# A change to a kernel

A Trainium2 kernel in raw Bass. Each change is traced through the code before it is run; then its result is given, and at the end why.

## The inputs

From the reference program:

~~~python
D_MODEL = 2048
BATCH = 1
SEQ = 256
DEPTH = 1
DEC_BATCH = 8
DEC_SEQ = 1
PAST_LEN = 2048
PAGE_SIZE = 128
CONV_WIDTH = D_MODEL // 2
RET_WIDTH = D_MODEL - CONV_WIDTH
RET_HEADS = 8
RET_HEAD_DIM = RET_WIDTH // RET_HEADS
CONV_K = 3
RET_CHUNK = 128
ROPE_BASE = 10000.0
IN_WIDTH = 3 * CONV_WIDTH + 4 * RET_WIDTH
PEER_HEADS = 8
PEER_NKEYS = 128
PEER_N = PEER_NKEYS * PEER_NKEYS
PEER_QDIM = 256
PEER_HALF = PEER_QDIM // 2
PEER_TOPK = 16
PEER_TOKEN_BLOCK = 128
EPS = 1e-6
GN_EPS = 1e-5
kernel_name = "hymba_conv_retention_peer_step"
_drawn_inputs = setup_inputs
def setup_inputs(seed: int = 0) -> dict:
    key = jax.random.key(seed)
    ks = jax.random.split(key, 16)
    f32 = jnp.float32
    nrm = lambda k, s, sc: jax.random.normal(k, s, f32) * sc
    return {
        'x_prompt': nrm(ks[0], (BATCH, SEQ, D_MODEL), 1.0),
        'x_sample': nrm(ks[1], (DEC_BATCH, DEC_SEQ, D_MODEL), 1.0),
        'state_conv': nrm(ks[2], (DEPTH, DEC_BATCH, CONV_K - 1, CONV_WIDTH), 1.0),
        'state_ret': nrm(ks[3], (DEPTH, DEC_BATCH, RET_HEADS, RET_HEAD_DIM, RET_HEAD_DIM), 1.0),
        'norm_mix_g': 1.0 + nrm(ks[4], (DEPTH, D_MODEL), 0.02),
        'w_in': nrm(ks[5], (DEPTH, D_MODEL, IN_WIDTH), D_MODEL ** -0.5),
        'conv_w': nrm(ks[6], (DEPTH, CONV_K, CONV_WIDTH), CONV_K ** -0.5),
        'ret_gn_g': 1.0 + nrm(ks[7], (DEPTH, RET_WIDTH), 0.02),
        'ret_gn_b': nrm(ks[8], (DEPTH, RET_WIDTH), 0.02),
        'w_out': nrm(ks[9], (DEPTH, D_MODEL, D_MODEL), D_MODEL ** -0.5),
        'norm_ffn_g': 1.0 + nrm(ks[10], (DEPTH, D_MODEL), 0.02),
        'peer_w_q': nrm(ks[11], (DEPTH, D_MODEL, PEER_HEADS * PEER_QDIM), D_MODEL ** -0.5),
        'peer_sub_keys': nrm(ks[12], (DEPTH, PEER_HEADS, 2, PEER_NKEYS, PEER_HALF), PEER_HALF ** -0.5),
        'peer_u': nrm(ks[13], (DEPTH, PEER_N, D_MODEL), D_MODEL ** -0.5),
        'peer_v': nrm(ks[14], (DEPTH, PEER_N, D_MODEL), PEER_HEADS ** -0.5),
        'norm_final_g': 1.0 + nrm(ks[15], (D_MODEL,), 0.02),
    }
def setup_inputs(seed=0):
    import zlib
    import numpy as np
    out = dict(_drawn_inputs(seed))
    spreads = {}
    factors = {'ret_gn_g': 11.877, 'ret_gn_b': 12.096, 'norm_final_g': 20.664, 'norm_ffn_g': 12.939}
    for name, (base, spread) in spreads.items():
        noise = np.random.default_rng([zlib.crc32(name.encode()), seed]).standard_normal(out[name].shape)
        drawn = base * np.exp(spread * noise) if base else spread * noise
        out[name] = __import__('jax').numpy.asarray(drawn.astype(out[name].dtype))
    for name, factor in factors.items():
        out[name] = (out[name] * factor).astype(out[name].dtype)
    return out
~~~

## The kernel

This version passes the check below. Parts that the changes do not touch are left out, as marked.

~~~python
from contextlib import ExitStack, contextmanager
import numpy as np
import concourse.bass as bass
from concourse import mybir
F32 = mybir.dt.float32
F32R = mybir.dt.float32r
U32 = mybir.dt.uint32
BF16 = mybir.dt.bfloat16
ALU = mybir.AluOpType
ACT = mybir.ActivationFunctionType
AX = mybir.AxisListType
P = 128
D = 2048
NPROMPT, NSAMPLE = 256, 8
T = NPROMPT + NSAMPLE
# ... lines 16 to 26 left out
BANKS = 4
# ... lines 28 to 123 left out
    decay = np.where(diff[None] >= 0, np.exp(np.maximum(diff, 0)[None] * log_g[:, None, None]), 0.0)
    put("decay", decay.transpose(1, 0, 2).reshape(P, -1))
    put("xi", np.exp((i[None, :] + 1.0) * log_g[:, None]).reshape(1, -1))
    put("zeta", np.exp((P - 1.0 - i[:, None]) * log_g[None, :]))
    put("gchunk", np.exp(P * log_g)[None])
    put("gone", np.exp(log_g)[None])
    put("diag", np.eye(P)[:, :NSAMPLE])
    at, n = CONSTS["diag"]
    c[0:STACK, at:at + n] = np.tile(np.eye(NSAMPLE), (STACK // NSAMPLE, 1))
    put("rows", ROW_STARTS + [0] + ROW_LENGTHS[:-1])
    return c
class Chain:
    def __init__(self, eng, sem):
        self.eng, self.sem, self.base, self.k = eng, sem, 0, 0
    def did(self, ins):
        ins.then_inc(self.sem, 1)
        self.k += 1
    def wait(self):
        self.eng.wait_ge(self.sem, self.base + self.k)
    @contextmanager
    def fori(self, lo, hi, per):
        base, k = self.base, self.k
        with self.eng.Fori(lo, hi) as i:
            self.base, self.k = base + k + (i - lo) * per, 0
            yield i
            assert self.k == per, f"{self.k} chained instructions in the loop's body, not {per}"
        self.base, self.k = base, k + (hi - lo) * per
def build(nc, halves, xT, conv_state, ret_state, norm_mix, conv_w, gn_g, gn_b, norm_ffn, keysT, norm_fin,
          consts, out_yT, out_conv, out_pret, out_sret):
    with ExitStack() as ctx:
        def sb(name, shape, dt=F32, scope=ctx):
            return scope.enter_context(nc.sbuf_tensor(name, shape, dt))
        def sem(name):
            return ctx.enter_context(nc.semaphore(name))
        raw = sb("raw", [P, RING, HALF, P])
        whi = sb("whi", [P, RING, HALF, P], F32R)
        wlo = sb("wlo", [P, RING, HALF, P], F32R)
        xhi = sb("xhi", [P, CH, T], F32R)
        xlo = sb("xlo", [P, CH, T], F32R)
        acc = sb("acc", [P, CH, T])
        keep = sb("keep", [P, KEEP])
        gains = sb("gains", [P, 3, CH])
        stats = sb("stats", [P, 3, T])
        meansq, rstd, newton = stats[:, 0], stats[:, 1], stats[:, 2]
        total = newton
        i1T = sb("i1T", [P, T, 2], BF16)
        i2T = sb("i2T", [P, T, 2], BF16)
        gate_parts = stats[:].rearrange("p a t -> p (a t)").bitcast(BF16)\
            .rearrange("p (n t d) -> p n t d", n=PARTS, d=2)
        iota16 = sb("iota16", [P, NK], BF16)
        pair = sb("pair", [P, 2, T])
        warm = sb("warm", [P, 4])
        r_tok = sb("r_tok", [P, 3])
        mix = ExitStack()
        xghi = sb("xghi", [P, CH, T], F32R, mix)
        xglo = sb("xglo", [P, CH, T], F32R, mix)
        tables = sb("tables", [P, NCONST - KEEP], F32, mix)
        vT = sb("vT", [P, T], F32, mix)
        kT = sb("kT", [P, T], F32, mix)
        qT = sb("qT", [P, T], F32, mix)
        swapped = sb("swapped", [P, T], F32, mix)
        rot = sb("rot", [P, T], F32, mix)
        v_tok = sb("v_tok", [P, 2, P], F32, mix)
        k_tok = sb("k_tok", [P, 2, P], F32, mix)
        v_parts = sb("v_parts", [P, 2, 2, NSAMPLE], F32R, mix)
        k_parts = sb("k_parts", [P, 2, 2, NSAMPLE], F32R, mix)
        vs_tok = sb("vs_tok", [STACK, P], F32, mix)
        ks_tok = sb("ks_tok", [STACK, P], F32R, mix)
        v_diag = sb("v_diag", [STACK, NSAMPLE, P], F32R, mix)
        scored = sb("scored", [P, 2, P], F32, mix)
        qx = sb("qx", [P, P], F32, mix)
        state1 = sb("state1", [P, P], F32, mix)
        state2 = sb("state2", [P, P], F32, mix)
        s_old = sb("s_old", [P, NSAMPLE, P], F32, mix)
        s_new = sb("s_new", [P, NSAMPLE, P], F32, mix)
        s_parts = sb("s_parts", [P, PARTS, NSAMPLE, P], BF16, mix)
        s_rest = sb("s_rest", [P, NSAMPLE, P], F32, mix)
        q_parts = sb("q_parts", [P, NSAMPLE, PARTS], BF16, mix)
        q_rest = sb("q_rest", [P, NSAMPLE], F32, mix)
        oT = sb("oT", [P, T], F32, mix)
        dev = sb("dev", [P, T], F32, mix)
        gnorm = sb("gnorm", [P, T], F32, mix)
        silu = sb("silu", [P, T], F32, mix)
        gn = sb("gn", [P, 2, HEADS], F32, mix)
        cw = sb("cw", [P, HEADS, 3], F32, mix)
        hcs = sb("hcs", [P, T], F32, mix)
        up = sb("up", [P, 2 + NPROMPT], F32, mix)
        us = sb("us", [P, 3, NSAMPLE], F32, mix)
        sconv = sb("sconv", [P, HEADS, 2, NSAMPLE], F32, mix)
        conv_out = sb("conv_out", [P, HEADS, 2 + 2 * NSAMPLE], F32, mix)
        yv = sb("yv", [P, T], F32, mix)
        rx = sb("rx", [P, T], F32, mix)
        rx2 = sb("rx2", [P, T], F32, mix)
        squares = sb("squares", [P, SQ_RING, T], F32, mix)
        mix.close()
        hid = sb("hid", [P, (LEAD + 1) * GROUP, T])
        here = hid[:, LEAD_TILES:].rearrange("p a t -> p (a t)").rearrange("p (i b k t) -> p i b k t", i=2, b=BLOCKS, k=QUAD)
        scope = ExitStack()
        route_mem = sb("route_mem", [P, ROUTE], F32, scope)
        scope.close()
        wexp_hi = sb("wexp_hi", [P, GROUP, T], F32R)
        wexp_lo = sb("wexp_lo", [P, GROUP, T], F32R)
        onehot1 = sb("onehot1", [P, GB, SPAN], BF16)
        gated1 = sb("gated1", [P, 2, PARTS, GB, SPAN], BF16)
        onehot2 = sb("onehot2", [P, 2, GB, P], BF16)
        assert SPAN * STAGED * GB <= GROUP * T
        stages = [sb("stage", [P, SPAN, STAGED * GB])[:],
                  route_mem[:, 0:SPAN * STAGED * GB].rearrange("p (k t) -> p k t", k=SPAN)]
        gates = nc.dram_tensor("gates", (2 * QUADS, P, BLOCKS, QUAD, STAGED * GB), F32).ap()
        def carver(region):
            at = [0]
            def carve(*shape):
                n = int(np.prod(shape))
                at[0] += n
                assert at[0] <= ROUTE
                names = " ".join("abcd"[:len(shape)])
                return region[:, at[0] - n:at[0]].rearrange(f"p ({names}) -> p {names}",
                                                            **dict(zip("abcd", shape)))
            return carve
        carve = carver(hid[:, ROUTE_AT:].rearrange("p a t -> p (a t)"))
        keys_sb = carve(SETS, NK)
        qs = carve(2, T)
        sc = carve(2, 2, NK)
        sc2 = carve(2, NK)
        best4 = carve(2, 4, TOPK)
        idx4 = carve(2, 4, TOPK).bitcast(U32)
        sval = carve(2, HEADS, 2, TOPK)
        sidx = carve(2, HEADS, 2, TOPK)
        cand1 = carve(2, NCAND)
        cand2 = carve(2, NCAND)
        pval = carve(2, TOPK)
        ppos = carve(2, TOPK).bitcast(U32)
        idle = carve(1)
        rows_sb = carve(2, TOPK)
        samp = carve(HEADS, 2, NK)
        packed = carve(2, NK)
        packed2 = carve(2, NK)
        pshift = carve(3, HEADS, TOPK)
        pexp = carve(3, HEADS, TOPK)
        carve = carver(route_mem[:])
        cand = carve(2, HEADS, NCAND)
        places = carve(2, HEADS, TOPK)
        rows16 = carve(TOPK).bitcast(BF16).rearrange("p (n a) -> p n a", n=2)
        marks = carve(SETS * TOPK * TOPK // 2).bitcast(BF16)
        marked = carve(SETS * TOPK * TOPK // 2).bitcast(BF16)
        twin = carve(SETS * TOPK).bitcast(BF16).rearrange("p (m d) -> p m d", d=2)
        row_of = carve(SETS, TOPK)
        keys1 = carve(SETS * TOPK // 2).bitcast(BF16)
        keys2 = carve(SETS * TOPK // 2).bitcast(BF16)
        pkval = carve(2, TOPK)
        pkidx = carve(2, TOPK).bitcast(U32)
        pkids = carve(2, 1, TOPK)
        pkcand = carve(NCAND)
        pkcand2 = carve(NCAND)
        pkpicks = carve(3, TOPK)
        pkbest = pkpicks[:, 0]
        pkpos = carve(TOPK).bitcast(U32)
        pkplaces = carve(1, TOPK)
        picks = carve(3, 3, HEADS, TOPK)
        pickv, pick1, pick2 = (picks[:, n] for n in range(3))
        pgate = carve(3, HEADS, TOPK)
        ptotal = carve(3, HEADS)
        precip = carve(3, HEADS)
        gate_rest = carve(1, T)
        bank = [ctx.enter_context(nc.psum_tensor(f"bank{b}", [P, 512], F32)) for b in range(8)]
        ones, ident, iota = (keep[:, CONSTS[n][0]:sum(CONSTS[n])] for n in ("ones", "ident", "iota"))
# ... lines 290 to 296 left out
        bank_free = [sem(f"bank_free{b}") for b in range(BANKS)]
# ... lines 298 to 306 left out
        silu_done = sem("silu_done")
# ... lines 308 to 340 left out
        y_ready = sem("y_ready")
# ... lines 342 to 366 left out
        dve_step = sem("dve_step")
        block = ctx.enter_context(nc.Block())
        def steps_of(h):
            if not isinstance(h, int):
# ... lines 371 to 374 left out
        def loads_tiles(h):
            return not isinstance(h, int) or h <= HEADS
# ... lines 377 to 391 left out
        def u_tile(g):
            return W_U0 if isinstance(g, int) and g == 0 else W_MAIN + (g - 1) * TILES_ROUND
        def v_tile(g):
            last = isinstance(g, int) and g == GROUPS - 1
# ... lines 396 to 441 left out
        def _(pool):
# ... lines 443 to 462 left out
            pool.wait_ge(y_ready, 2 * HEADS)
# ... lines 464 to 490 left out
        def _(act):
            def hi_half(r, off):
                s = off % RING
                act.wait_ge(raw_full[s], 16 * (r + off // RING + 1))
                if not (isinstance(r, int) and RING * r + off < RING):
                    act.wait_ge(half_used, RING * r + off - (RING - 1))
                nc.scalar.copy(whi[:, s], raw[:, s]).then_inc(hi_done, 1)
            def ahead(r, k):
                hi_half(r, 2 * k + 2)
                hi_half(r, 2 * k + 3)
            def tile_done(r, k):
                act.wait_ge(half_used, RING * r + 2 * k + 2)
            def squares_of(c, n, src):
                if not (isinstance(n, int) and n < CH + 2):
                    act.wait_ge(sq_used, n - 1)
                nc.scalar.activation(pair[:, c % 2], src, ACT.Square).then_inc(sq_ready, 1)
            def root(n):
                act.wait_ge(ms_ready, n - 1)
                nc.scalar.activation(rstd, meansq, ACT.Abs_reciprocal_sqrt).then_inc(root_ready, 1)
            def root_of_sum(n):
                act.wait_ge(sum_done, n)
                nc.scalar.activation(rstd, bank[7][:, 0:T], ACT.Abs_reciprocal_sqrt, scale=1.0 / D)\
                    .then_inc(root_ready, 1)
            def load_root(n):
                nc.scalar.activation(warm[:, n + 1:n + 2], warm[:, 0:1], ACT.Abs_reciprocal_sqrt)
            def state_parts(p):
                for sem_, of, need, done in ((snew_ready, s_new, 0, s_part1), (s_rest1, s_rest, 1, s_part2)):
                    for t in range(2):
                        act.wait_ge(sem_, 2 * p + t + 1)
                        some = slice(4 * t, 4 * t + 4)
                        nc.scalar.copy(s_parts[:, need, some], of[:, some]).then_inc(done, 1)
            def swap(k):
                nc.scalar.copy(swapped[0:64], bank[k][64:128, 0:T])
                nc.scalar.copy(swapped[64:128], bank[k][0:64, 0:T]).then_inc(swap_ready, 1)
            def times_gains(i, c):
                nc.scalar.activation(xghi[:, c, :], acc[:, c, :], ACT.Identity, scale=gains[:, i, c:c + 1])\
                    .then_inc(xh_ready, 1)
            act.wait_ge(warm_set, 1)
            load_root(0)
            act.wait_ge(gain_in, 16)
            for c in range(CH):
                if c % 4 == 0:
                    act.wait_ge(x_in[c // 4], 16)
                times_gains(0, c)
                if c == 3:
                    hi_half(0, 0)
                if c == 11:
                    hi_half(0, 1)
            def first_squares():
                hi_half(0, 2)
                hi_half(0, 3)
                for c in range(CH):
                    if c >= SQ_RING + 2:
                        act.wait_ge(sq_used, c - SQ_RING + 1)
                    place = squares[:, c % SQ_RING] if c > 1 else pair[:, c]
                    nc.scalar.activation(place, acc[:, c, :], ACT.Square).then_inc(sq_ready, 1)
                    if c == HALF - 1:
                        hi_half(0, 4)
                for off in (5, 6):
                    hi_half(0, off)
                root_of_sum(1)
                hi_half(0, 7)
                ahead(0, 3)
            def head(h):
                r, first = h * 2, isinstance(h, int) and h == 0
                tiles, att, norm = steps_of(h)
                if first:
                    first_squares()
                elif loads_tiles(h):
                    ahead(r, 0)
                if att:
                    act.wait_ge(turned, h)
                    nc.scalar.copy(v_tok[:], bank[4][:, 0:2 * P].rearrange("p (c e) -> p c e", c=2))
                    nc.scalar.copy(vs_tok[:], bank[4][0:STACK, 2 * P:3 * P]).then_inc(tok_ready, 1)
                if norm:
                    root(h)
                if loads_tiles(h) and not first:
                    ahead(r, 1)
                if att:
                    act.wait_ge(st_done, h)
                    nc.scalar.copy(state1[:], bank[7][:, 0:P]).then_inc(s1_ready, 1)
                    state_parts(h - 1)
                if tiles:
                    tile_done(r, 1)
                    if not first:
                        act.wait_ge(rot_ready, h * 2)
                    swap(1)
                if loads_tiles(h) and not first:
                    ahead(r, 2)
                if att:
                    act.wait_ge(o_done, h)
                    nc.scalar.copy(oT[:, 0:NPROMPT], bank[6][:, 0:NPROMPT]).then_inc(o_ready, 1)
                    act.wait_ge(bank_free[3], h)
                    nc.scalar.activation(silu[:], silu[:], ACT.Silu).then_inc(silu_done, 1)
                if tiles:
                    tile_done(r, 2)
                    act.wait_ge(rot_ready, h * 2 + 1)
                    swap(2)
                if loads_tiles(h) and not first:
                    ahead(r, 3)
                if att:
                    act.wait_ge(dev_ready, h)
                    nc.scalar.activation(gnorm[:], dev[:], ACT.Square).then_inc(dsq_ready, 1)
            for h in range(2):
                head(h)
            with act.Fori(2, HEADS) as h:
                head(h)
            for h in range(HEADS, HEADS + 2):
                head(h)
            load_root(1)
            r0 = W_CONV // 2
            for k in range(BANKS, T_CONV):
                ahead(r0, k)
            r0 = W_OUT // 2
            for c in range(CH):
                ahead(r0, c)
                act.wait_ge(x1_ready, c + 1)
                squares_of(c, CH + c, acc[:, c, :])
                times_gains(1, c)
            samp_sets = samp.rearrange("p h c k -> p (h c) k")
            def scores_out(j, b):
                act.wait_ge(sc_done, j + 1)
                if not isinstance(j, int) or j >= 2:
                    act.wait_ge(top_done, j - 1)
                if isinstance(j, int) and j == 0:
                    act.wait_ge(r_tok_ready, 1)
                for t in range(2):
                    nc.scalar.activation(sc[:, b, t], bank[4 + b][:, t * NK:(t + 1) * NK], ACT.Identity,
                                         scale=r_tok[:, t:t + 1])
                nc.scalar.activation(samp_sets[0:NSAMPLE, bass.ds(j, 1)],
                                     bank[4 + b][0:NSAMPLE, 2 * NK:3 * NK].unsqueeze(1), ACT.Identity,
                                     scale=r_tok[0:NSAMPLE, 2:3]).then_inc(sc_ready, 1)
            r0 = W_Q // 2
            act.wait_ge(keys_in, 32)
            def query_tiles(i):
                for k in range(4):
                    ahead(r0 + i * 2, k)
                    first = isinstance(i, int) and i == 0
                    if first and k == 0:
                        root_of_sum(2)
                    tile_done(r0 + i * 2, k)
                    if not (first and k < 2):
                        act.wait_ge(sc_done, i * 4 + k - 1)
                    nc.scalar.copy(qs[:, k % 2], bank[k][:, 0:T]).then_inc(q_ready, 1)
                    if not (first and k == 0):
                        scores_out(i * 4 + k - 1, (k - 1) % 2)
                    act.wait_ge(x2_ready, i * 4 + k + 1)
                    nc.scalar.copy(xhi[:, bass.ds(i * 4 + k, 1), :], pair[:, k % 2].unsqueeze(1)).then_inc(x2h_ready, 1)
            query_tiles(0)
            with act.Fori(1, SETS // 4) as i:
                query_tiles(i)
            scores_out(SETS - 1, (SETS - 1) % 2)
            def gelu_out(r, k, g):
                tile_done(r, k)
                b = k % BANKS
                nc.scalar.activation(hid[:, slot_of(g, k)], bank[b][:, 0:T].unsqueeze(1), ACT.Gelu)\
                    .then_inc(bank_free[b], 1)
            def stage_out(n):
                act.wait_ge(gb_used, n + 1)
                b, t0 = n // STAGED, n % STAGED * GB
                i = stage_of(b)
                if t0 == 0 and stored_of(b, i):
                    act.wait_ge(gates_stored[i], 16 * stored_of(b, i))
                nc.scalar.copy(stages[i][:, :, t0:t0 + GB], bank[4 + n % 2][:].rearrange("p (t a) -> p a t", t=GB))\
                    .then_inc(gb_out, 1)
            def fetch_gates(g, i):
                wait_gates(act, g // (GROUPS // 2))
                act.dma_start(here[:, i], gates[2 * g + i]).then_inc(gates_in[i], 16)
            for n in range(LEAD_TILES):
                r, k = C_LEAD // 2, n
                ahead(r, k)
                if n == EXP_AT:
                    act.wait_ge(gate_shift, 1)
                    nc.scalar.activation(pexp[:, 0:2], pshift[:, 0:2], ACT.Exp)
                    nc.scalar.activation(pexp[0:NSAMPLE, 2], pshift[0:NSAMPLE, 2], ACT.Exp).then_inc(gate_exp, 1)
                for m in LEAD_BATCHES.get(n - 1, ()):
                    stage_out(m)
# ... lines 668 to 680 left out
            def rounds(g):
                r = C_MAIN // 2 + g * (TILES_ROUND // 2)
                for k in range(TILES_ROUND):
                    ahead(r, k)
# ... lines 685 to 693 left out
            def v_round(g, buf):
                r = C_TAIL // 2 + (g - MIXED) * (GROUP // 2)
                for k in range(GROUP):
                    ahead(r, k)
# ... lines 698 to 705 left out
            for c in range(CH):
                if c % 2 == 0 and c // 2 < GROUP - 1:
                    ahead(r, c // 2)
                act.wait_ge(bank_free[c % BANKS],
# ... lines 710 to 715 left out
        def _(pe):
# ... lines 717 to 726 left out
            def out_free(o4, off):
                if o4 is None or isinstance(o4, int) and BANKS * o4 + off < BANKS:
                    return
                pe.wait_ge(bank_free[off % BANKS], o4 + off // BANKS)
# ... lines 731 to 754 left out
            def turn(p):
                pe.wait_ge(bank_free[0], p + 1)
# ... lines 757 to 769 left out
            def states(p):
                if not (isinstance(p, int) and p == 0):
# ... lines 772 to 800 left out
            def head(h):
                r, first = h * 2, isinstance(h, int) and h == 0
                tiles, att, _ = steps_of(h)
                for k, part in enumerate((turn, states, outputs, mean)):
                    if att:
                        part(h - 1)
                    if tiles:
                        tile(r, k, h, k, xghi, xglo, norm_waits(0) if first and k == 0 else ({}, {}),
                             (lambda: sum_over_partitions(1)) if first and k == 2 else None)
                    elif loads_tiles(h):
                        tile(W_CONV // 2, k, W_CONV // BANKS, k, xghi, xglo)
                if att:
# ... lines 813 to 820 left out
            def out_tiles(i):
                first = isinstance(i, int) and i == 0
                for k in range(4):
                    w = ({}, {})
                    if first and k == 0:
                        w = tuple({c: [(y_ready, y_turn(s * HALF + c) + 1)] for c in range(HALF)} for s in range(2))
                    if not first:
                        pe.wait_ge(x1_ready, i * 4 + k - 3)
                    tile(W_OUT // 2 + i * 2, k, FREED_U0 if first else None, k, xhi, xlo, w)
# ... lines 830 to 832 left out
            def score(j, b):
                pe.wait_ge(q_ready, j + 1)
                if not isinstance(j, int) or j >= 2:
# ... lines 836 to 840 left out
            def query_tiles(i):
                first = isinstance(i, int) and i == 0
                for k in range(4):
                    w = norm_waits(CH // 2) if first and k == 0 else ({}, {})
                    if first:
# ... lines 846 to 852 left out
                    if first and k == 0:
                        sum_over_partitions(2)
                    else:
                        if first and k == 1:
# ... lines 857 to 869 left out
            def batch(n, e):
                pe.wait_ge(gb_ready, n + 1)
                if not (isinstance(n, int) and n < 2):
# ... lines 873 to 935 left out
        def _(dve):
# ... lines 937 to 943 left out
            def ahead(r, k):
                lo_half(r, 2 * k + 2)
                lo_half(r, 2 * k + 3)
            def tile_done(r, k):
                dve.wait_ge(half_used, RING * r + 2 * k + 2)
            def mean_square(scale, eps, src, need):
                for s_, n_ in need:
                    dve.wait_ge(s_, n_)
                v.tensor_scalar(meansq, src, scale, eps, ALU.mult, ALU.add).then_inc(ms_ready, 1)
            def reciprocal_root(n, out=rstd, mean=meansq, scale=1.0):
                dve.wait_ge(root_ready, n)
                ch.did(v.scalar_tensor_tensor(out=newton, in0=rstd, scalar=-0.5 * scale, in1=mean, op0=ALU.mult, op1=ALU.mult))
                ch.wait()
                ch.did(v.tensor_tensor(newton, newton, rstd, ALU.mult))
                ch.wait()
                ch.did(v.scalar_tensor_tensor(out=out, in0=newton, scalar=1.5, in1=rstd, op0=ALU.add, op1=ALU.mult))
                ch.wait()
            def times_gains_low(i, c):
                dve.wait_ge(xh_ready, i * CH + c + 1)
                ins = v.scalar_tensor_tensor(out=xglo[:, c, :], in0=acc[:, c, :], scalar=gains[:, i, c:c + 1],
                                             in1=xghi[:, c, :].bitcast(F32), op0=ALU.mult, op1=ALU.subtract)
# ... lines 965 to 979 left out
            def first_norm():
# ... lines 981 to 994 left out
                reciprocal_root(1, rx[:], bank[7][:, 0:T], 1.0 / D)
# ... lines 996 to 999 left out
                ch.did(v.tensor_tensor(four, four, rx[:].unsqueeze(1).to_broadcast([P, 4, T]), ALU.mult))
                ch.wait()
            def rotate(dst, b, cos, sin, n):
                dve.wait_ge(swap_ready, n + 1)
                if not (isinstance(n, int) and n == 0):
                    dve.wait_ge(rot_ready, n)
                v.tensor_tensor(dst[:], bank[b][:, 0:T], table(cos), ALU.mult).then_inc(bank_free[b], 1)
                ch.did(v.tensor_tensor(rot[:], swapped[:], table(sin), ALU.mult))
                ch.wait()
                v.tensor_tensor(dst[:], dst[:], rot[:], ALU.add).then_inc(rot_ready, 1)
            def of_head(name, p, n=1):
                return table(name)[:, bass.ds(p * n, n)]
            def attention_in(p):
                dve.wait_ge(turned, p + 1)
                v.tensor_scalar(k_tok[:], bank[5][:, 0:2 * P].rearrange("p (c e) -> p c e", c=2),
                                of_head("zeta", p), None, ALU.mult)
                v.tensor_copy(ks_tok[:], bank[5][0:STACK, 2 * P:3 * P])
                v.tensor_tensor(scored[:], bank[6][:, 0:2 * P].rearrange("p (c e) -> p c e", c=2),
                                of_head("decay", p, P).unsqueeze(1).to_broadcast([P, 2, P]), ALU.mult)
                v.tensor_tensor(qx[:], qT[:, P:2 * P], of_head("xi", p, P), ALU.mult)
                dve.wait_ge(tok_ready, p + 1)
                v.tensor_tensor(v_diag[:], vs_tok[:].unsqueeze(1).to_broadcast([STACK, NSAMPLE, P]),
                                table("diag")[0:STACK].unsqueeze(2).to_broadcast([STACK, NSAMPLE, P]),
                                ALU.mult).then_inc(att_ready, 1)
            def new_states(p):
                dve.wait_ge(st_done, p + 1)
                dve.wait_ge(s1_ready, p + 1)
                if not (isinstance(p, int) and p == 0):
                    dve.wait_ge(st_stored, p * 32)
                v.scalar_tensor_tensor(out=state2[:], in0=state1[:], scalar=of_head("gchunk", p),
                                       in1=bank[7][:, P:2 * P], op0=ALU.mult, op1=ALU.add)
                dve.wait_ge(s_in, (p + 1) * 16)
                for t in range(2):
                    v.scalar_tensor_tensor(
                        out=s_new[:, 4 * t:4 * t + 4, :], in0=s_old[:, 4 * t:4 * t + 4, :],
                        scalar=of_head("gone", p), in1=bank[4 + t][:].rearrange("p (b e) -> p b e", b=4),
                        op0=ALU.mult, op1=ALU.add).then_inc(snew_ready, 1)
                for t in range(2):
                    some = slice(4 * t, 4 * t + 4)
                    dve.wait_ge(s_part1, 2 * p + t + 1)
                    v.tensor_tensor(s_rest[:, some], s_new[:, some], s_parts[:, 0, some], ALU.subtract)\
                        .then_inc(s_rest1, 1)
                for t in range(2):
                    some = slice(4 * t, 4 * t + 4)
                    dve.wait_ge(s_part2, 2 * p + t + 1)
                    v.tensor_tensor(s_parts[:, 2, some], s_rest[:, some], s_parts[:, 1, some], ALU.subtract)\
                        .then_inc(s_parts_ready, 1)
            def query_parts(p):
                dve.wait_ge(rot_ready, p * 2 + 2)
                ch.did(v.tensor_copy(q_parts[:, :, 0], qT[:, NPROMPT:T]))
                ch.wait()
                ch.did(v.tensor_tensor(q_rest[:], qT[:, NPROMPT:T], q_parts[:, :, 0], ALU.subtract))
                ch.wait()
                ch.did(v.tensor_copy(q_parts[:, :, 1], q_rest[:]))
                ch.wait()
                v.tensor_tensor(q_parts[:, :, 2], q_rest[:], q_parts[:, :, 1], ALU.subtract).then_inc(q_parts_ready, 1)
            def sample_outputs(p):
                dve.wait_ge(o_ready, p + 1)
                v.tensor_reduce(oT[:, NPROMPT:T], bank[6][:, NPROMPT:NPROMPT + PARTS * NSAMPLE]
                                .rearrange("p (s n) -> p s n", n=PARTS), AX.X, ALU.add).then_inc(os_ready, 1)
            def deviation(p):
                dve.wait_ge(o_ready, p + 1)
                dve.wait_ge(mean_done, p + 1)
                v.scalar_tensor_tensor(out=dev[:], in0=bank[7][:, 0:T], scalar=-1.0 / HD, in1=oT[:],
                                       op0=ALU.mult, op1=ALU.add).then_inc(dev_ready, 1)
            def normed(p):
                reciprocal_root(p + 2)
                if not (isinstance(p, int) and p == 0):
                    dve.wait_ge(y_ready, y_turn(p) if isinstance(p, int) else p)
                ch.did(v.tensor_tensor(yv[:], dev[:], rstd, ALU.mult))
                ch.wait()
                ch.did(v.tensor_scalar(yv[:], yv[:], gn[:, 0, bass.ds(p, 1)], gn[:, 1, bass.ds(p, 1)],
                                       ALU.mult, ALU.add))
                ch.wait()
                dve.wait_ge(silu_done, p + 1)
                ch.did(v.tensor_tensor(yv[:], yv[:], silu[:], ALU.mult))
                split_y(p)
            def parts_of(x, hi, lo, ready):
                twice = x[:, NPROMPT:T].unsqueeze(1).to_broadcast([P, 2, NSAMPLE])
                ch.did(v.tensor_copy(hi, twice))
                ch.wait()
                v.tensor_tensor(lo, twice, hi.bitcast(F32), ALU.subtract).then_inc(ready, 1)
            def values_out(h):
                tile_done(h * 2, 0)
                v.tensor_tensor(vT[:], bank[0][:, 0:T], rx[:], ALU.mult).then_inc(bank_free[0], 1)
                dve.wait_ge(bank_free[0], h + 1)
                parts_of(vT, v_parts[:, :, 0], v_parts[:, :, 1], v_parts_ready)
            def gates_out(p):
                dve.wait_ge(half_used, RING * (p * 2) + 2 * BANKS)
                v.tensor_tensor(silu[:], bank[3][:, 0:T], rx[:], ALU.mult).then_inc(bank_free[3], 1)
            def head(h):
                r, first = h * 2, isinstance(h, int) and h == 0
                tiles, att, norm = steps_of(h)
                if loads_tiles(h):
                    ahead(r, 0)
                if first:
                    first_norm()
                    values_out(h)
                if norm:
                    mean_square(1.0 / HD, GN_EPS, bank[7][:, 0:T], [(var_done, h - 1)])
                if att:
                    attention_in(h - 1)
                if tiles and not first:
                    values_out(h)
                if loads_tiles(h) and not first:
                    ahead(r, 1)
                if att:
                    new_states(h - 1)
                if loads_tiles(h) and not first:
                    ahead(r, 2)
# ... lines 1110 to 1135 stand in the diff
                ch.wait()
                v.tensor_tensor(xlo[:, bass.ds(c, 1), :], yv[:].unsqueeze(1),
                                xhi[:, bass.ds(c, 1), :].bitcast(F32), ALU.subtract).then_inc(y_ready, 1)
            for h in range(2):
                head(h)
            with ch.fori(2, HEADS, 14) as h:
                head(h)
            def conv_ahead(k):
                if k > BANKS:
                    ahead(W_CONV // 2, k)
            def channel(c):
                r, o4, j = W_CONV // 2, W_CONV // BANKS, c
                sel = bass.ds(c, 1)
                conv_ahead(3 * j)
                dve.wait_ge(y_ready, y_turn(HEADS + c))
                ch.did(v.tensor_copy(us[:, 0:2, :], sconv[:, sel].rearrange("p c a b -> p (c a) b")))
                conv_ahead(3 * j + 1)
                bh, bc, bb = ((3 * j + n) % BANKS for n in range(3))
                tile_done(r, 3 * j)
                v.tensor_tensor(hcs[:], bank[bh][:, 0:T], rx2[:], ALU.mult).then_inc(bank_free[bh], 1)
                tile_done(r, 3 * j + 1)
                dve.wait_ge(bank_free[bh], o4 + (3 * j) // BANKS + 1)
                ch.did(v.tensor_tensor(us[:, 2, :], bank[bc][:, NPROMPT:T], hcs[:, NPROMPT:T], ALU.mult))
                v.tensor_tensor(up[:, 2:], bank[bc][:, 0:NPROMPT], hcs[:, 0:NPROMPT], ALU.mult)\
                    .then_inc(bank_free[bc], 1)
                dve.wait_ge(bank_free[bc], o4 + (3 * j + 1) // BANKS + 1)
                ch.wait()
                taps = [cw[:, sel, n:n + 1].rearrange("p c n -> p (c n)") for n in range(3)]
                v.tensor_copy(conv_out[:, sel, 0:2].rearrange("p c n -> p (c n)"), up[:, NPROMPT:])
                ch.did(v.tensor_copy(conv_out[:, sel, 2:].rearrange("p c n -> p (c n)"),
                                     us[:, 1:3, :].rearrange("p a b -> p (a b)")))
                v.tensor_scalar(yv[:, 0:NPROMPT], up[:, 0:NPROMPT], taps[0], None, ALU.mult)
                ch.did(v.tensor_scalar(yv[:, NPROMPT:], us[:, 0, :], taps[0], None, ALU.mult))
                for n in range(1, 3):
                    ch.wait()
                    v.scalar_tensor_tensor(out=yv[:, 0:NPROMPT], in0=up[:, n:n + NPROMPT], scalar=taps[n],
                                           in1=yv[:, 0:NPROMPT], op0=ALU.mult, op1=ALU.add)
                    ch.did(v.scalar_tensor_tensor(out=yv[:, NPROMPT:], in0=us[:, n, :], scalar=taps[n],
                                                  in1=yv[:, NPROMPT:], op0=ALU.mult, op1=ALU.add))
                conv_ahead(3 * j + 2)
                tile_done(r, 3 * j + 2)
                ch.wait()
                v.tensor_tensor(yv[:], yv[:], bank[bb][:, 0:T], ALU.mult).then_inc(bank_free[bb], 1)
                dve.wait_ge(bank_free[bb], o4 + (3 * j + 2) // BANKS + 1)
                ch.did(v.tensor_tensor(yv[:], yv[:], rx[:], ALU.mult))
                split_y(HEADS + c)
            head(HEADS)
            ch.did(v.memset(up[:, 0:2], 0.0))
            channel(0)
            mean_square(1.0 / HD, GN_EPS, bank[7][:, 0:T], [(var_done, HEADS)])
            ahead(W_CONV // 2, BANKS)
            normed(HEADS - 1)
            for c in range(1, HEADS):
                channel(c)
            for c in range(CH):
                ahead(W_OUT // 2, c)
                tile_done(W_OUT // 2, c)
                v.tensor_tensor(acc[:, c, :], bank[c % BANKS][:, 0:T], acc[:, c, :], ALU.add).then_inc(x1_ready, 1)
                if c:
                    add_square(c - 1, CH + c - 1, pair[:, (c - 1) % 2])
                    times_gains_low(1, c - 1)
            add_square(CH - 1, 2 * CH - 1, pair[:, 1])
            times_gains_low(1, CH - 1)
            def x2_product(n, e):
                if not (isinstance(n, int) and n < 2):
                    dve.wait_ge(norm_ready, CH + n - 1)
                c = bass.ds(n, 1)
                v.scalar_tensor_tensor(out=pair[:, e:e + 1], in0=acc[:, c, :],
                                       scalar=gains[:, 1, c], in1=rstd.unsqueeze(1),
                                       op0=ALU.mult, op1=ALU.mult).then_inc(x2_ready, 1)
            def x2_low(n, e):
                dve.wait_ge(x2h_ready, n + 1)
                c = bass.ds(n, 1)
                v.tensor_tensor(xlo[:, c, :], pair[:, e:e + 1], xhi[:, c, :].bitcast(F32), ALU.subtract)\
                    .then_inc(norm_ready, 1)
            def hold():
                ch.wait()
                v.memset(idle, 0.0)
            paced = [2 * C_LEAD + 2]
            def pace():
# ... lines 1216 to 1240 left out
            def top_set(j, b, k, step=no_step):
                dve.wait_ge(sc_ready, j + 1)
                if not (isinstance(j, int) and j == 0):
# ... lines 1244 to 1257 left out
            def query_tiles(i):
                for k in range(4):
                    ahead(W_Q // 2 + i * 2, k)
                    if isinstance(i, int) and k == 0:
# ... lines 1262 to 1266 left out
                    if isinstance(i, int) and k == 1:
# ... lines 1268 to 1282 left out
            def sums(out, lists, middle):
                first, second = lists
                at = 0
                for a0, na, nb in RECTS:
# ... lines 1287 to 1291 left out
                    last = v.tensor_tensor(o, first[place + (slice(a0, a0 + na),)].unsqueeze(k + 1).to_broadcast(shape),
# ... lines 1293 to 1301 left out
            def marked_sum(out, n, m, values, step):
                def view(x):
                    return x[0:n, 0:m * TOPK * TOPK].rearrange("p (m k a) -> p m k a", k=TOPK, a=TOPK)
                ch.did(v.tensor_tensor(view(marked), view(marks), values.to_broadcast([n, m, TOPK, TOPK]), ALU.mult))
# ... lines 1306 to 1397 left out
            for n, t in ROWS:
                nt = t.stop - t.start
                last = v.tensor_tensor(pgate[0:n, t], pexp[0:n, t],
                                       precip[0:n, t].unsqueeze(3).to_broadcast([n, nt, HEADS, TOPK]), ALU.mult)
# ... lines 1402 to 1417 left out
            def batch_in(n):
# ... lines 1419 to 1432 left out
                for part in range(PARTS):
                    last = v.tensor_tensor(gated1[:, e, part].rearrange("p t (a d) -> p t a d", d=2),
                                           onehot1[:].rearrange("p t (a d) -> p t a d", d=2),
                                           gate_parts[:, part, tokens_of(b)].unsqueeze(2).to_broadcast(shape),
                                           ALU.mult)
                last.then_inc(gb_ready, 1)
            def hidden(freed):
                for b in range(BANKS):
                    dve.wait_ge(bank_free[b], freed)
            while paced[0] < 2 * (C_LEAD + BATCH_AT - 1) + 2:
                pace()
            for n in range(BATCH_AT - 1, LEAD_TILES):
                ahead(C_LEAD // 2, n)
                for m in LEAD_BATCHES.get(n + 1, ()):
                    batch_in(m)
            def weigh(g, j, buf):
                if j < QUAD:
                    for k in (2 * j, 2 * j + 1):
# ... lines 1451 to 1456 left out
                        v.tensor_tensor(one, one, here[:, k // QUAD, :, k % QUAD], ALU.mult).then_inc(gt_ready, 1)
# ... lines 1458 to 1463 left out
            def add_out(r, k, off, j):
                dve.wait_ge(half_used, RING * r + 2 * k + j % 2 + 1)
                v.tensor_tensor(acc[:, j, :], bank[off % BANKS][:, 0:T], acc[:, j, :], ALU.add)\
                    .then_inc(bank_free[off % BANKS], 1)
# ... lines 1468 to 1473 left out
            def rounds(g):
# ... lines 1475 to 1477 left out
                for k in range(TILES_ROUND):
                    ahead(r, k)
# ... lines 1480 to 1489 left out
            def v_round(g, buf):
# ... lines 1491 to 1493 left out
                for k in range(GROUP):
                    ahead(r, k)
# ... lines 1496 to 1504 left out
            for k in range(GROUP):
                if k < GROUP - 1:
                    ahead(r, k)
# ... lines 1508 to 1513 left out
            for c, n in FINAL:
                part = acc[:, c:c + n, :]
                v.tensor_tensor(part, part, rstd.unsqueeze(1).to_broadcast([P, n, T]), ALU.mult).then_inc(y_out, 1)
# ... lines 1517 to 1575 left out
~~~

## The check

Each version is built for the chip and then run in the instruction-level simulator with its race detector on. The run must end, and the outputs must be finite and agree with the reference within bounds. A version can fail by a data race, a semaphore race, a deadlock, NaN or inf, wrong values, a read of memory that it has not written, or a refusal by the build. The simulator fills memory that was never written with NaN and refuses most reads of bytes that still belong to an earlier tile.

## Change 1, to the kernel above

~~~diff
--- before.py
+++ after.py
@@ -1110,26 +1110,23 @@
                 if att:
                     dve.wait_ge(o_done, h)
                     sample_outputs(h - 1)
+                    gates_out(h - 1)
                 if norm:
                     normed(h - 2)
-                if att:
-                    gates_out(h - 1)
                 if tiles:
                     tile_done(r, 1)
                     rotate(kT, 1, "cosk", "sink", h * 2)
                     dve.wait_ge(rot_ready, h * 2 + 1)
                     parts_of(kT, k_parts[:, 0], k_parts[:, 1], k_parts_ready)
-                if loads_tiles(h) and not first:
-                    ahead(r, 3)
-                if tiles:
                     tile_done(r, 2)
                     rotate(qT, 2, "cosq", "sinq", h * 2 + 1)
                     query_parts(h)
-                    if first:
-                        ahead(r, 3)
-                        ch.did(v.tensor_tensor(rx2[:], rx[:], rx[:], ALU.mult))
                 if att:
                     deviation(h - 1)
+                if loads_tiles(h):
+                    ahead(r, 3)
+                if tiles and first:
+                    ch.did(v.tensor_tensor(rx2[:], rx[:], rx[:], ALU.mult))
             def split_y(c):
                 ch.wait()
                 ch.did(v.tensor_copy(xhi[:, bass.ds(c, 1), :], yv[:].unsqueeze(1)))
~~~

### Trace

1. The hunk, move by move.
 a. `gates_out(h - 1)` moves above `normed(h - 2)`. It touches `bank[3]`, `silu`, `bank_free[3]` and `half_used`. `normed` touches `yv`, `dev`, `rstd`, `silu` and `silu_done`.
 b. `ahead(r, 3)` moves from between the k and q rotations to after `deviation(h - 1)`. For the first head it was inside `if first:`. It touches ring halves 8 and 9 of round r.
 c. `deviation(h - 1)` now precedes `ahead(r, 3)`. It touches `dev`, `oT`, `bank[7]`, `dev_ready` and `mean_done`.
 d. The first head's `rx2` product moves last.

2. Move b: could the later `ahead(r, 3)` starve a tile that `deviation` waits for?
 - `tile_done(r, k)` waits for `RING * r + 2 * k + 2`. With r = 2h and four tiles of two halves per head, RING is 4, so tile k uses halves 2k and 2k+1.
 - `ahead(r, 2)` supplies halves 6 and 7, tile 3's pair. `ahead(r, 3)` supplies 8 and 9, which belong to the next head.
 - `deviation(h - 1)` waits for `mean_done`. On PE the loop `for k, part in enumerate((turn, states, outputs, mean))` runs `mean(h - 1)` before tile 3 of head h. Only halves up to 5 come before it, so there is no cycle here.
 - ACT issues its own `ahead(r, 3)` before `act.wait_ge(dev_ready, h)`, so the high halves do not depend on the moved DVE work.

3. Moves b and d at the ends.
 - h = 0: old and new both run `ahead(0, 3)` after `query_parts(0)`, and `deviation` is absent because `att` is false. The `rx2` product remains one chained instruction, with `first` only.
 - h = 8: `loads_tiles(8)` holds, so `ahead(16, 3)` runs as before.
 - Loop h = 2..7: `ch.fori(2, HEADS, 14)` asserts 14 chained instructions. The moves add or drop none: `gates_out` and `deviation` use no `ch.did`, and `rx2` is confined to `first`. The build's assertion still sees the same count.

4. Move a: who owns `silu` between `gates_out` and `normed`? There is one buffer, `silu = sb("silu", [P, T], F32, mix)`, with no second slot.
 - Raw write: `v.tensor_tensor(silu[:], bank[3][:, 0:T], rx[:], ALU.mult).then_inc(bank_free[3], 1)`.
 - ACT, in place: `act.wait_ge(bank_free[3], h)`, then `nc.scalar.activation(silu[:], silu[:], ACT.Silu).then_inc(silu_done, 1)`.
 - Read: `dve.wait_ge(silu_done, p + 1)`, then `ch.did(v.tensor_tensor(yv[:], yv[:], silu[:], ALU.mult))`.

 At h = 1, `gates_out(0)` brings `bank_free[3]` to 1. ACT's head(1) passes its wait, activates head 0's gates and brings `silu_done` to 1.

 At h = 2, the old order ran `normed(0)`, which consumed that data, and only then `gates_out(1)`. The new order runs `gates_out(1)` first: `silu` now holds head 1's raw gates, and `bank_free[3]` becomes 2. Then `normed(0)` waits for `silu_done >= 1`, already met since head 1, and reads `silu`.

5. Does anything order that read against ACT's second activation?
 - ACT in head(2) waits for `o_done` 2, copies `oT`, and waits for `bank_free[3] >= 2`. That wait is met by the moved `gates_out(1)`, which comes before the read. ACT may therefore write `silu` while DVE works through the three instructions of `reciprocal_root(2)` and the two of `yv`.
 - The root's wait, `root_ready >= 2`, comes from `root(2)`, which ACT issues earlier than its Silu, so it orders nothing after the Silu.
 - `y_ready` is not waited on for p = 0, and in general it concerns `yv`.
 - `silu_done >= 1` is a value from the previous activation; the second one would make it 2.

 ACT's write of `silu` and DVE's read of it are unordered in both directions. This is a data race on SBUF, present on every schedule in the sense that no wait covers it.

6. The middle trip, h = 5: `gates_out(4)` releases ACT with `bank_free[3]` = 5, while `normed(3)` waits only for `silu_done >= 4`. The same gap appears. At h = 8, `gates_out(7)` precedes `normed(6)`, again the same. The final `normed(HEADS - 1)` waits for `silu_done >= 8` with no later `gates_out`, so it is sound.

7. Values: whichever side wins, `normed(0)` multiplies by head 1's gates, raw or activated, never head 0's. The output would be finite but wrong for heads 0 to 6. No hang follows: each wait in the moved group is still fed by instructions ahead of it.

8. Ranking. The overwritten gate is a certain value fault, but it is seen only when outputs are compared. The unordered ACT write against the DVE read at h = 2 is met earlier, during the run with the race detector on. The forecast is a data race on `silu`, with wrong values behind it.

Verdict before the run: it fails with a data race (chance of passing: 2 in 100).

### Result

The version failed with a data race.

~~~text
RaceCondition: Single-core race (core 0)
READ(silu) without proper synchronization with prior op WRITE(silu) which is Activation instruction #88, but this READ is only synchronized with Activation instructions through #87.
Prior Instruction I-1172 : ACT Activation wait:S[bank_free3]>=R[Activation_Activation___fori_1097_i_snap_1100] out=[dt.float32@silu_set:[[264, 128], [1, 264]]] in=[dt.float32@silu_set:[[264, 128], [1, 264]], 0, 1, 0] func=ActivationFunctionType.Silu  update:S[silu_done]++1
Current Instruction I-22180 : DVE TensorTensor wait:S[silu_done]>=R[DVE_tmp_22038] out=[dt.float32@yv_set:[[264, 128], [1, 264]]] in=[dt.float32@yv_set:[[264, 128], [1, 264]], dt.float32@silu_set:[[264, 128], [1, 264]]] op=AluOpType.mult  update:S[dve_step]++1
~~~

## Trying a fix

Steps 4 and 5 found this: the Silu write of `silu`, Activation #88, is not covered by the `silu_done` wait of the DVE read, synchronized only through #87. The repair must place `gates_out(h - 1)`, whose `bank_free[3]` releases that write, after `normed(h - 2)`; only that line moves.

~~~diff
--- before.py
+++ after.py
@@ -1111,7 +1111,8 @@
                     dve.wait_ge(o_done, h)
                     sample_outputs(h - 1)
-                    gates_out(h - 1)
                 if norm:
                     normed(h - 2)
+                if att:
+                    gates_out(h - 1)
                 if tiles:
                     tile_done(r, 1)
~~~

ACT's next Silu again waits for a `bank_free[3]` increment that follows the old gates' read, so the single `silu` buffer suffices. The loop keeps 14 chained instructions and no space is added. The early `deviation` waits for `mean_done`, which PE raises before tile 3; the late `ahead(r, 3)` only feeds the next head. A left-out wait in PE's parts could still hide a deadlock, but none is likely. Chance of passing: 94 in 100.

The patched version passed the check.

The patched version passed, confirming that `gates_out(h - 1)` after `normed(h - 2)` cures the race; it was not run on a chip. It gives up the early release of `bank_free[3]`; the other moves stay, none tested alone. "The repair must place" is too strong: a second `silu` slot, alternating by head, would also serve, its space unshown. "only feeds the next head" fails at h = 8, where `ahead(16, 3)` feeds convolution tile 4.

## Why change 1 failed

The deciding rule comes from the code: a wait does not cover what the signalling engine issues after the increments it counts, and the count `normed` waits for on `silu_done` leaves out the Silu that `gates_out` has just released. In the passing kernel `normed(h - 2)` stood before `gates_out(h - 1)`, and `split_y` begins with `ch.wait()`, so the read finished first. A chip would be harmed (not run): DVE itself overwrites the gates, and the Trainium skill's overview says engines synchronize only through semaphores.

The trace in hindsight. Steps 4 and 5 decided it. One detail of step 5 is false: inside the loop `p` is not a Python int, so `normed` does wait on `y_ready` at p = 0, but for a count of 0, which orders nothing, so the forecast stands. In step 2, "which belong to the next head" is false at h = 8, where halves 8 and 9 of round 16 belong to convolution tile 4; its argument about `deviation` does not rest on that. The result settles that the race is reported before any value comparison. The wrong values of step 7 were not run separately; the patched version does not have them, since each head's gates are used before the next head's are written. Steps 2 and 3 are borne out by the patched version, which keeps the moves of `ahead(r, 3)`, `deviation` and `rx2`, built with the count of 14 and ran to the end.

To carry over. When a producer is moved ahead of the consumer of the previous item in a single buffer, the producer itself overwrites the item before it is used. Check also whether its semaphore releases another engine to write that buffer, and whether anything orders that newer write against the consumer's read. A higher wait count in the consumer could order the two, but it would not bring the overwritten item back.
